# A change to a kernel

A Trainium2 kernel in Tile. Each change is traced through the code before it is run; then its result is given, and at the end why.

## The inputs

From the reference program:

~~~python
D_MODEL = 1024
BATCH = 1
SEQ = 512
DEPTH = 2
N_Q_HEADS = 8
N_KV_HEADS = 2
HEAD_DIM = 64
Q_GROUP = N_Q_HEADS // N_KV_HEADS
WINDOW = 128
BLOCK = 128
ROPE_THETA = 500000.0
ROT_DIM = HEAD_DIM // 4
ATTN_WIDTH = N_Q_HEADS * HEAD_DIM
KV_WIDTH = N_KV_HEADS * HEAD_DIM
NEG_INF = -1e30
CONV_WIDTH = D_MODEL // 2
CONV_K = 3
SSM_WIDTH = D_MODEL // 2
SSM_GROUP = 16
SSM_GROUPS = SSM_WIDTH // SSM_GROUP
SSM_STATE = 64
DT_MIN = 1e-3
DT_MAX = 1e-1
N_BRANCH = 3
GATE_WIDTH = N_BRANCH * D_MODEL
FFN_HIDDEN = -(-8 * D_MODEL // (3 * 256)) * 256
NORM_EPS = 1e-6
IN_SIZES = (ATTN_WIDTH, KV_WIDTH, KV_WIDTH, CONV_WIDTH, CONV_WIDTH, CONV_WIDTH, SSM_WIDTH, GATE_WIDTH)
IN_COLS = sum(IN_SIZES)
IN_SPLITS = tuple(int(v) for v in np.cumsum(IN_SIZES)[:-1])
kernel_name = "hybrid_gated_swa_conv_s5_block"
~~~

The reference program's inputs, by name, type and shape:

~~~text
x: float32 [1, 512, 1024]
norm_mix: float32 [2, 1024]
w_in: float32 [2, 1024, 5888]
b_gate: float32 [2, 3072]
attn_sinks: float32 [2, 8]
w_attn_o: float32 [2, 512, 1024]
conv_w: float32 [2, 3, 512]
w_conv_o: float32 [2, 512, 1024]
ssm_a_re: float32 [2, 32, 64]
ssm_a_im: float32 [2, 32, 64]
ssm_b_re: float32 [2, 32, 64, 16]
ssm_b_im: float32 [2, 32, 64, 16]
ssm_c_re: float32 [2, 32, 16, 64]
ssm_c_im: float32 [2, 32, 16, 64]
ssm_d: float32 [2, 512]
ssm_log_dt: float32 [2, 32]
w_ssm_glu: float32 [2, 512, 512]
w_ssm_o: float32 [2, 512, 1024]
w_mix_o: float32 [2, 1024, 1024]
norm_ffn: float32 [2, 1024]
w_ffn_in: float32 [2, 1024, 5632]
w_ffn_out: float32 [2, 2816, 1024]
norm_final: float32 [1024]
~~~

## The kernel

This version passes the check below.

~~~python
from contextlib import ExitStack
import numpy as np
import concourse.bass as bass
import concourse.tile as tile
from concourse import mybir
from concourse._compat import with_exitstack
F32 = mybir.dt.float32
F32R = mybir.dt.float32r
I32 = mybir.dt.int32
AF = mybir.ActivationFunctionType
ALU = mybir.AluOpType
PSUM = bass.MemoryType.PSUM
P = 128
D = 1024
S = 512
DEPTH = 2
KT = D // P
NH = 8
NKV = 2
HD = 64
NB = S // P
ROT = 16
HALF = ROT // 2
THETA = 500000.0
CW = 512
GRP = 16
NSTATE = 64
TJ = 4
NCK = S // TJ
FFN = 2816
EPS = 1e-6
SSM_AT = [
    (1, 2, 13, 15, 18, 22, 31),
    (14, 15, 17, 19, 22, 26, 32),
    (18, 19, 22, 24, 27, 30, 33),
    (23, 24, 27, 29, 31, 34, 35),
]
TAB_AT = [(0, 3), (20, 21)]
ATT_AT, ATT_LAG = (0, 1, 3, 5, 7), 4
FGROUPS = [(0, 6), (6, 12), (12, 18), (18, 22)]
NPLAIN = 5
NF = FFN // P
HS = S // 2
OFF_K, OFF_V, OFF_CB, OFF_CC, OFF_CX, OFF_U, OFF_G = 512, 640, 768, 1280, 1792, 2304, 2816
V_NM, V_NF, V_BG, V_CW, V_SD, V_SK, V_LEN = 0, 8, 16, 40, 52, 56, 64
V_FIN = DEPTH * V_LEN
V_ALL = V_FIN + 8
@with_exitstack
def hybrid_kernel(ctx, tc, xin, wst, wsp, vec, ssp, ssb, sbt, cst, out):
    nc = tc.nc
    V, A, T = nc.vector, nc.scalar, nc.tensor
    cp = ctx.enter_context(tc.tile_pool(name="cp", bufs=1))
    wp = ctx.enter_context(tc.tile_pool(name="wp", bufs=3))
    up = ctx.enter_context(tc.tile_pool(name="up", bufs=1))
    sp = ctx.enter_context(tc.tile_pool(name="sp", bufs=2))
    ps = ctx.enter_context(tc.tile_pool(name="ps", bufs=1, space=PSUM))
    dr = ctx.enter_context(tc.tile_pool(name="dr", bufs=1, space=bass.MemoryType.DRAM))
    NU2 = 60
    NHI, NLO, NRAW = 6, 5, 5
    EARLY, AHEAD, FETCHED = 6, 48, 2
    def u2(shape, dt=F32, name="u2"):
        return up.tile(shape, dt, tag="u2", bufs=NU2, name=name)
    def mmps(shape, name):
        return ps.tile(shape, F32, tag="mm", bufs=4, name=name)
    def auxps(shape, name):
        return ps.tile(shape, F32, tag="aux", bufs=4, name=name)
    def small(shape, name, dt=F32, bufs=2):
        return sp.tile(shape, dt, tag=name, bufs=bufs, name=name)
    vecs = cp.tile([P, V_ALL], F32, name="vecs")
    csts = cp.tile([P, 4 * P + NB * ROT + 2 * GRP], F32, name="csts")
    mask = csts[:, 0 : 3 * P]
    ident = csts[:, 3 * P : 4 * P]
    rope = csts[:, 4 * P : 4 * P + NB * ROT].rearrange("p (n two e) -> p n two e", n=NB, two=2)
    same_h = csts[:, 4 * P + NB * ROT :].rearrange("p (g h) -> p g h", g=2)
    ones = cp.tile([P, P], F32, name="ones")
    nc.gpsimd.memset(ones, 1.0)
    A.activation(small([P, 1], "warm"), ones[:, 0:1], AF.Square)
    pwarm = mmps([P, P], "pwarm")
    for _ in range(9):
        T.matmul(pwarm, ones, ones, start=True, stop=True)
    items = []
    def plan(*sizes):
        for n in sizes:
            items.append((plan.chunks, n))
            plan.chunks += 1
    plan.chunks = 0
    pairs = 0
    for l in range(DEPTH):
        plan(*[1024] * 22)
        for b in range(3):
            plan(*([1024] * KT + [S] * 12 if b == 2 else [1024] * 2 + [S, 1024] * 6 + [S] * 2))
        plan(*[1024] * KT)
        for f0, f1 in FGROUPS:
            for f in range(f0, f1):
                if f < NPLAIN:
                    plan(1024, 1024)
                else:
                    items.append((pairs, None))
                    pairs += 1
            per = 8 // (f1 - f0)
            plan(*[per * (f1 - f0) * P] * (8 // per))
    plan(1024)
    ready = []
    loaded = [0]
    raws = []
    def wraw(name="raw", dt=F32):
        return wp.tile([P, 1024], dt, tag="raw", bufs=NRAW, name=name)
    def whi(name="whi", dt=F32R):
        return wp.tile([P, 1024], dt, tag="whi", bufs=NHI, name=name)
    def wlo(name="wlo", dt=F32R):
        return wp.tile([P, 1024], dt, tag="wlo", bufs=NLO, name=name)
    def fetch_chunk(queue=nc.sync, parts=1):
        i, n = items[loaded[0]]
        loaded[0] += 1
        if n is None:
            r1, r2, h4 = wraw("r1"), wraw("r2"), u2([P, S], F32R, "h4")
            nc.sync.dma_start(r2, wsp[i, :, 1024:2048])
            nc.gpsimd.dma_start(h4, wsp[i, :, 2048 : 2048 + S])
            nc.gpsimd.dma_start(r2, wsp[i, :, 2048:3072], accum_op=ALU.add)
            nc.sync.dma_start(r1, wsp[i, :, 0:1024])
            raws.append((i, r1, r2, h4))
            return None
        if loaded[0] > EARLY:
            hi = whi()
            nc.gpsimd.dma_start(hi[:, :n], wst[i, :, :n])
            raws.append((i, n, hi))
            return None
        raw = wraw()
        n //= parts
        cuts = [slice(j * n, (j + 1) * n) for j in range(parts)]
        for c in cuts:
            dma = queue.dma_start(raw[:, c], wst[i, :, c])
        raws.append((raw, cuts))
        return dma
    def lo_of(lo, raw, hi):
        V.tensor_tensor(out=lo, in0=raw, in1=hi.bitcast(F32), op=ALU.subtract)
        return lo
    def rest_of(lo, hi, src):
        A.activation(lo, hi.bitcast(F32), AF.Copy, scale=-1.0)
        nc.gpsimd.dma_start(lo, src, accum_op=ALU.add)
        return lo
    fetched = [0]
    def item_steps():
        if not raws:
            fetch_chunk()
        got = raws.pop(0)
        while sum(1 + (len(x) > 3) for x in raws) < fetched[0] and loaded[0] < len(items):
            fetch_chunk()
        if len(got) == 2:
            raw, cuts = got
            hi, lo = whi(), wlo()
            for c in cuts:
                A.copy(hi[:, c], raw[:, c])
                yield
                lo_of(lo[:, c], raw[:, c], hi[:, c])
                yield
            ready.append((cuts[-1].stop * 3 // P, (hi, lo)))
            return
        if len(got) == 3:
            i, n, hi = got
            lo = wlo()
            rest_of(lo[:, :n], hi[:, :n], wst[i, :, :n])
            ready.append((n * 3 // P, (hi, lo)))
            yield
            return
        i, r1, r2, h4 = got
        a, b = slice(0, S), slice(S, 2 * S)
        p4 = (h4, rest_of(u2([P, S], F32R, "l4"), h4, wsp[i, :, 2048 : 2048 + S]))
        yield
        h1 = whi("h1")
        A.copy(h1, r1)
        r3 = wraw("r3")
        V.tensor_tensor(out=r3[:, a], in0=r2[:, a], in1=r1[:, a], op=ALU.add)
        yield
        V.tensor_tensor(out=r3[:, b], in0=r3[:, a], in1=r1[:, b], op=ALU.add)
        yield
        h2 = whi("h2")
        A.copy(h2, r2)
        p1 = (h1, lo_of(wlo("l1"), r1, h1))
        yield
        h3 = whi("h3")
        A.copy(h3, r3)
        p2 = (h2, lo_of(wlo("l2"), r2, h2))
        yield
        p3 = (h3, lo_of(wlo("l3"), r3, h3))
        part = lambda p, c: (p[0][:, c], p[1][:, c])
        ready.append((44,
            dict(a11=part(p1, a), a12=part(p1, b), s1=part(p2, a), s3=part(p2, b),
                 s2=part(p3, a), s4=part(p3, b), a22=part(p4, a))
        ))
        yield
    def load_chunk():
        for _ in item_steps():
            pass
    feeding = []
    def feed(steps=1000):
        while steps and sum(n for n, _ in ready) < AHEAD and (feeding or raws or loaded[0] < len(items)):
            if not feeding:
                feeding.append(item_steps())
            if next(feeding[0], "end") == "end":
                feeding.pop()
            steps -= 1
    def take():
        while not ready:
            feed(1)
        return ready.pop(0)[1]
    def chunk():
        w = take()
        feed()
        return w
    def mm3(o, w, x, start, stop, more=False):
        (wh, wl), (xh, xl) = w, x
        for i, (a, b) in enumerate(((wh, xh), (wh, xl), (wl, xh))):
            T.matmul(o, a, b, start=start and i == 0, stop=stop and i == 2, skip_group_check=more)
    def gemm(o, w, kcols, xs):
        n = len(xs)
        for k in range(n):
            c = kcols(k)
            mm3(o, (w[0][:, c], w[1][:, c]), xs[k], k == 0, k == n - 1)
    def split(src, scale, shape=(P, S), hi=None, lo=None, on_v=False):
        if hi is None:
            hi, lo = u2(list(shape), F32R, "hi"), u2(list(shape), F32R, "lo")
        if scale is None:
            A.copy(hi, src)
            V.tensor_tensor(out=lo, in0=src, in1=hi.bitcast(F32), op=ALU.subtract)
        else:
            if on_v:
                V.tensor_scalar(out=hi, in0=src, scalar1=scale, scalar2=None, op0=ALU.mult)
            else:
                A.activation(hi, src, AF.Copy, scale=scale)
            V.scalar_tensor_tensor(
                out=lo, in0=src, scalar=scale, in1=hi.bitcast(F32), op0=ALU.mult, op1=ALU.subtract
            )
        return hi, lo
    def norm_accumulate(x, ssum, n=S):
        sq = u2([P, n], F32, "sq")
        A.activation(sq, x, AF.Square)
        if ssum is None:
            return sq
        V.tensor_tensor(out=ssum, in0=ssum, in1=sq, op=ALU.add)
        return ssum
    def norm_steps(ssum, got, n=NB, bank=auxps):
        pm = bank([P, n], "pm")
        parts = ssum if isinstance(ssum, list) else [ssum]
        for i in range(n):
            for j, part in enumerate(parts):
                T.matmul(
                    pm[:, i : i + 1], part[:, i * P : (i + 1) * P], ones[:, 0:1],
                    start=j == 0, stop=j == len(parts) - 1,
                )
        ms = small([P, n], "n_ms")
        V.tensor_scalar(out=ms, in0=pm, scalar1=1.0 / D, scalar2=EPS, op0=ALU.mult, op1=ALU.add)
        half = small([P, n], "n_half", I32)
        V.tensor_scalar(out=half, in0=ms.bitcast(I32), scalar1=1, scalar2=None, op0=ALU.logical_shift_right)
        y0 = small([P, n], "n_y0", I32)
        V.tensor_scalar(out=y0, in0=half, scalar1=-1.0, scalar2=float(0x5F3759DF), op0=ALU.mult, op1=ALU.add)
        hs = small([P, n], "n_hs")
        V.tensor_scalar(out=hs, in0=ms, scalar1=-0.5, scalar2=None, op0=ALU.mult)
        y = y0.bitcast(F32)
        for it in range(3):
            t = small([P, n], f"n_t{it}")
            V.tensor_tensor(out=t, in0=y, in1=y, op=ALU.mult)
            V.tensor_tensor(out=t, in0=t, in1=hs, op=ALU.mult)
            yn = small([P, n], f"n_y{it + 1}")
            V.scalar_tensor_tensor(out=yn, in0=t, scalar=1.5, in1=y, op0=ALU.add, op1=ALU.mult)
            y = yn
        yield
        pr = bank([P, n * P], "pr")
        for i in range(n):
            T.transpose(pr[:, i * P : (i + 1) * P], y[:, i : i + 1].to_broadcast([P, P]), ident)
        got += [y, pr]
        yield
    def broadcast_of(pr, want_r2=False):
        rb = u2([P, S], F32, "rb")
        A.copy(rb, pr)
        r2 = None
        if want_r2:
            r2 = u2([P, S], F32, "r2")
            V.tensor_tensor(out=r2, in0=rb, in1=rb, op=ALU.mult)
        return rb, r2
    def vcol(l, base, i):
        return vecs[:, l * V_LEN + base + i : l * V_LEN + base + i + 1]
    def ts(out, in0, s1, s2, o0, o1=None):
        if s2 is None:
            V.tensor_scalar(out=out, in0=in0, scalar1=s1, scalar2=None, op0=o0)
        else:
            V.tensor_scalar(out=out, in0=in0, scalar1=s1, scalar2=s2, op0=o0, op1=o1)
        return out
    def tt(out, a, b, op):
        V.tensor_tensor(out=out, in0=a, in1=b, op=op)
        return out
    def stt(out, a, s, b, o0, o1):
        V.scalar_tensor_tensor(out=out, in0=a, scalar=s, in1=b, op0=o0, op1=o1)
        return out
    KC = lambda k: slice(k * P, (k + 1) * P)
    PARTS = [(g2, j) for g2 in range(2) for j in range(TJ)]
    def rows_of_part(g2, j):
        return slice((g2 * TJ + j) * GRP, (g2 * TJ + j + 1) * GRP)
    xt = [u2([P, S], F32, "x") for _ in range(KT)]
    fetch_chunk(nc.scalar, 2)
    for k in range(KT):
        nc.sync.dma_start(xt[k], xin[:, k])
        if k == 0:
            nc.sync.dma_start(vecs, vec)
        if k == 3:
            fetch_chunk()
    xg = []
    first = item_steps()
    with tc.manual_schedule(engines={mybir.EngineType.DVE, mybir.EngineType.Activation}):
        for k in range(KT):
            if k == 4:
                load_chunk()
                third = fetch_chunk()
            if k < 2:
                next(first)
            xg.append(split(xt[k], vcol(0, V_NM, k), on_v=k < 4))
            if k < 2:
                next(first)
            if k == 1:
                next(first, None)
    with tc.issue_after(third.ins):
        nc.sync.dma_start(csts, cst)
    def u_products(ssum):
        pus, got = [auxps([P, S], "pu") for _ in range(4)], []
        norm = norm_steps(ssum, got, bank=mmps)
        for kk in range(4):
            w = chunk()
            for k2 in range(2):
                k = 2 * kk + k2
                for o in range(4):
                    c = slice(k2 * S + o * P, k2 * S + (o + 1) * P)
                    mm3(pus[o], (w[0][:, c], w[1][:, c]), xg[k], k == 0, k == KT - 1)
                if k == 5:
                    next(norm)
        return pus, norm, got
    b_cs = []
    def u_evacuated(pus, norm, got):
        b_cs.append(wraw("b_c").rearrange("p (i q h) -> p i q h", i=4, q=16))
        nc.sync.dma_start(b_cs[-1], ssb[:, len(b_cs) - 1])
        next(norm)
        rb, r2 = broadcast_of(got[1], True)
        uts = []
        for o in range(4):
            if o % 2 == 0:
                both = wraw("uts").rearrange("p (o q c) -> p o q c", o=2, q=4)
            u = u2([P, TJ, NCK], F32, "uperm")
            tt(
                u.rearrange("p j c -> p c j"), pus[o].rearrange("p (c j) -> p c j", j=TJ),
                rb.rearrange("p (c j) -> p c j", j=TJ), ALU.mult,
            )
            ut = both[:, o % 2]
            for g2, jr in PARTS:
                nc.sync.dma_start(ut[rows_of_part(g2, jr)], u[g2::2, TJ - 1 - jr])
            uts.append(ut)
        return uts, got[0], rb, r2
    def q_products(pq, ws, kks, ns):
        for kk in kks:
            for n in ns:
                for k in (2 * kk, 2 * kk + 1):
                    c = slice((k % 2) * S, (k % 2) * S + S)
                    mm3(
                        pq[n], [xg[k][i][:, n * P : (n + 1) * P] for i in range(2)],
                        [ws[kk][i][:, c] for i in range(2)], k == 0, k == KT - 1,
                    )
    def first_products(ssum):
        u = u_products(ssum)
        pq, ws = [mmps([P, S], "pqb") for _ in range(NB - 1)], [chunk()]
        q_products(pq, ws, [0], range(NB - 1))
        u = u_evacuated(*u)
        ws.append(chunk())
        q_products(pq, ws, [1], range(NB - 1))
        pq.append(mmps([P, S], "pqb"))
        q_products(pq, ws, [0, 1], [NB - 1])
        return u + ((pq, ws),)
    fetched[0] = FETCHED
    ssum = None
    for k in range(KT):
        ssum = norm_accumulate(xt[k], ssum)
    uts, rcol, rb, r2, qprod = first_products(ssum)
    NQ = 16
    LQ = DEPTH * NQ
    sspt = cp.tile([P, 3, LQ], F32, name="sspt")
    with tc.issue_after(third.ins):
        nc.sync.dma_start(sspt, ssp)
    hb = cp.tile([P, DEPTH, 24], F32, name="hb")
    sink8 = cp.tile([P, DEPTH, NH], F32, name="sink8")
    for l in range(DEPTH):
        ts(sink8[:, l], vecs[:, l * V_LEN + V_SK : l * V_LEN + V_SK + NH], 8.0, None, ALU.mult)
        ts(hb[:, l], vecs[:, l * V_LEN + V_BG : l * V_LEN + V_BG + 24], 0.5, None, ALU.mult)
    _n = [0]
    def tiny(dt=F32, shape=(P, LQ)):
        _n[0] += 1
        return cp.tile(list(shape), dt, name=f"ssm_c{_n[0]}")
    def tmp(dt=F32, shape=(P, LQ)):
        return sp.tile(list(shape), dt, tag="ssm_tmp", bufs=8, name="ssm_tmp")
    MAGIC = 12582912.0
    def round_of(x, factor):
        k = tmp()
        ts(k, x, factor, MAGIC, ALU.mult, ALU.add)
        k2 = tmp()
        ts(k2, k, MAGIC, None, ALU.subtract)
        return k2
    def exp_of(x0):
        x = ts(tmp(), x0, -87.0, 88.0, ALU.max, ALU.min)
        k = round_of(x, 1.4426950408889634)
        f = stt(tmp(), k, -0.693359375, x, ALU.mult, ALU.add)
        f = stt(tmp(), k, 2.12194440e-4, f, ALU.mult, ALU.add)
        p = ts(tmp(), f, 1.0 / 5040, None, ALU.mult)
        q = tmp()
        for c in (1.0 / 720, 1.0 / 120, 1.0 / 24, 1.0 / 6, 0.5, 1.0):
            stt(q, p, c, f, ALU.add, ALU.mult)
            p, q = q, p
        e = ts(q, k, 127.0, 8388608.0, ALU.add, ALU.mult)
        ei = sp.tile([P, LQ], I32, tag="ssm_ei", bufs=1, name="ssm_ei")
        V.tensor_copy(ei, e)
        o = tiny()
        stt(o, p, 1.0, ei.bitcast(F32), ALU.add, ALU.mult)
        return o
    def sincos_of(y):
        k = round_of(y, 1.0 / (2 * np.pi))
        c1 = 6.28125
        c2 = 0.0019350051879882812
        c3 = 2 * np.pi - c1 - c2
        r = stt(tmp(), k, -c1, y, ALU.mult, ALU.add)
        r = stt(tmp(), k, -c2, r, ALU.mult, ALU.add)
        r = stt(tmp(), k, -c3, r, ALU.mult, ALU.add)
        h = ts(tmp(), r, 0.5, None, ALU.mult)
        h2 = tt(tmp(), h, h, ALU.mult)
        fact = [1.0]
        for i in range(1, 15):
            fact.append(fact[-1] * i)
        def poly(n0):
            cs = [(-1) ** i / fact[2 * i + n0] for i in range(7)]
            p = ts(tmp(), h2, cs[6], None, ALU.mult)
            for i in range(5, 0, -1):
                p = stt(tmp(), p, cs[i], h2, ALU.add, ALU.mult)
            return p, cs[0]
        p, c0 = poly(1)
        s = stt(tiny(), p, c0, h, ALU.add, ALU.mult)
        p, c0 = poly(0)
        c = ts(tiny(), p, c0, None, ALU.add)
        return double_angle(c, s)
    def double_angle(c, s):
        s2 = stt(tiny(), s, 2.0, c, ALU.mult, ALU.mult)
        t = tt(tmp(), s, s, ALU.mult)
        c2 = ts(tiny(), t, -2.0, 1.0, ALU.mult, ALU.add)
        return c2, s2
    a_re, a_im, logdt = sspt[:, 0], sspt[:, 1], sspt[:, 2]
    dt = exp_of(logdt)
    er = exp_of(tt(tiny(), a_re, dt, ALU.mult))
    c1_, s1_ = sincos_of(tt(tiny(), a_im, dt, ALU.mult))
    pw = cp.tile([P, 2, TJ + 1, LQ], F32, name="pw")
    V.memset(pw[:, 0, 0], 1.0)
    V.memset(pw[:, 1, 0], 0.0)
    tt(pw[:, 0, 1], er, c1_, ALU.mult)
    tt(pw[:, 1, 1], er, s1_, ALU.mult)
    for lo_, hi_, by in ((2, 3, 1), (3, 5, 2)):
        n = hi_ - lo_
        dst = [pw[:, i, lo_:hi_] for i in range(2)]
        src = [pw[:, i, lo_ - by : hi_ - by] for i in range(2)]
        m = [pw[:, i, by : by + 1].to_broadcast([P, n, LQ]) for i in range(2)]
        t1 = sp.tile([P, 4, LQ], F32, tag="pw_t1", bufs=1, name="pw_t1")
        t2 = sp.tile([P, 4, LQ], F32, tag="pw_t2", bufs=1, name="pw_t2")
        tt(t1[:, :n], src[0], m[0], ALU.mult)
        tt(t2[:, :n], src[1], m[1], ALU.mult)
        tt(dst[0], t1[:, :n], t2[:, :n], ALU.subtract)
        tt(t1[:, :n], src[0], m[1], ALU.mult)
        tt(t2[:, :n], src[1], m[0], ALU.mult)
        tt(dst[1], t1[:, :n], t2[:, :n], ALU.add)
    den = tt(tmp(), a_re, a_re, ALU.mult)
    d2 = tt(tmp(), a_im, a_im, ALU.mult)
    den = tt(tmp(), den, d2, ALU.add)
    rden = tiny()
    V.reciprocal(rden, den)
    nre = ts(tiny(), pw[:, 0, 1], -1.0, None, ALU.add)
    nim = pw[:, 1, 1]
    f_re, f_im = tiny(), tiny()
    t = tt(tmp(), nre, a_re, ALU.mult)
    t2 = tt(tmp(), nim, a_im, ALU.mult)
    t = tt(tmp(), t, t2, ALU.add)
    tt(f_re, t, rden, ALU.mult)
    t = tt(tmp(), nim, a_re, ALU.mult)
    t2 = tt(tmp(), nre, a_im, ALU.mult)
    t = tt(tmp(), t, t2, ALU.subtract)
    tt(f_im, t, rden, ALU.mult)
    cph, sph = c1_, s1_
    r4 = er
    for _ in range(2):
        cph, sph = double_angle(cph, sph)
        r4 = tt(tiny(), r4, r4, ALU.mult)
    pf = cp.tile([P, 2, TJ, LQ], F32, name="pf")
    fb = [f.unsqueeze(1).to_broadcast([P, TJ, LQ]) for f in (f_re, f_im)]
    p1 = [pw[:, i, 1 : TJ + 1] for i in range(2)]
    t1 = sp.tile([P, TJ, LQ], F32, tag="pw_t1", bufs=1, name="pw_t1")
    t2 = sp.tile([P, TJ, LQ], F32, tag="pw_t2", bufs=1, name="pw_t2")
    tt(t1, p1[0], fb[0], ALU.mult)
    tt(t2, p1[1], fb[1], ALU.mult)
    tt(pf[:, 0], t1, t2, ALU.subtract)
    tt(t1, p1[0], fb[1], ALU.mult)
    tt(t2, p1[1], fb[0], ALU.mult)
    tt(pf[:, 1], t1, t2, ALU.add)
    pft = auxps([P, 2, P], "pft")
    for i in range(2):
        T.transpose(pft[:, i], pf[:, i].rearrange("p j q -> p (j q)"), ident)
    pfs = cp.tile([P, 2, P], F32, name="pfs")
    A.copy(pfs, pft)
    pfd = dr.tile([TJ, DEPTH, NQ, 2, 2, NSTATE], F32, name="pfd")
    nc.sync.dma_start(pfd.rearrange("j l q i g s -> (j l q) (i g s)"), pfs.rearrange("p i n -> p (i n)"))
    bd = cp.tile([P, 2, NQ, 2, GRP], F32, name="bd")
    nc.gpsimd.memset(bd, 0.0)
    kpad = cp.tile([P, 2, 2 * TJ - 1, GRP], F32, name="kpad")
    nc.gpsimd.memset(kpad, 0.0)
    def cplx(o_re, o_im, a, b, t1, t2):
        tt(t1, a[0], b[0], ALU.mult)
        tt(t2, a[1], b[1], ALU.mult)
        tt(o_re, t1, t2, ALU.subtract)
        tt(t1, a[0], b[1], ALU.mult)
        tt(t2, a[1], b[0], ALU.mult)
        tt(o_im, t1, t2, ALU.add)
    def cplx_apart(o, a, b, shape, neg_im=False):
        t = u2([P, 2] + shape[1:], F32, "apt")
        t1, t2 = t[:, 0], t[:, 1]
        for i in range(2):
            tt(t1, a[0], b[i], ALU.mult)
            tt(t2, a[1], b[1 - i], ALU.mult)
            for g2 in range(2):
                rows = slice(g2 * 64, g2 * 64 + 64)
                if i == 0:
                    tt(o[0][rows, :, g2], t1[rows], t2[rows], ALU.subtract)
                elif neg_im:
                    stt(o[1][rows, :, g2], t1[rows], -1.0, t2[rows], ALU.mult, ALU.subtract)
                else:
                    tt(o[1][rows, :, g2], t1[rows], t2[rows], ALU.add)
    def ssm_params(l, store):
        qs = slice(l * NQ, (l + 1) * NQ)
        b_c = b_cs[l]
        fb = [f[:, qs].unsqueeze(2).to_broadcast([P, NQ, GRP]) for f in (f_re, f_im)]
        cplx_apart([bd[:, 0], bd[:, 1]], [b_c[:, 0], b_c[:, 1]], fb, [P, NQ, GRP])
        store.append(b_c)
    def ssm_tables(l, half, store):
        nq = NQ // 2
        qs = slice(l * NQ + half * nq, l * NQ + (half + 1) * nq)
        tc_, tn_ = (wraw("tab").rearrange("p (q c) -> p q c", q=nq) for _ in range(2))
        store.append((tc_, tn_))
        V.memset(tc_[:, :, 0:1], 1.0)
        V.memset(tn_[:, :, 0:1], 0.0)
        c, s = cph[:, qs], sph[:, qs]
        n = 1
        while n < NCK:
            t1 = u2([P, nq, NCK // 2], F32, "tabt")[:, :, :n]
            t2 = u2([P, nq, NCK // 2], F32, "tabt")[:, :, :n]
            ang = [v.unsqueeze(2).to_broadcast([P, nq, n]) for v in (c, s)]
            cplx(tc_[:, :, n : 2 * n], tn_[:, :, n : 2 * n], [tc_[:, :, :n], tn_[:, :, :n]], ang, t1, t2)
            n *= 2
            if n < NCK:
                s2, c2, t = small([P, nq], "ph_s"), small([P, nq], "ph_c"), small([P, nq], "ph_t")
                stt(s2, s, 2.0, c, ALU.mult, ALU.mult)
                tt(t, s, s, ALU.mult)
                ts(c2, t, -2.0, 1.0, ALU.mult, ALU.add)
                c, s = c2, s2
            if n == NCK // 2:
                yield
        yield
    def ssm_octet(l, o, ut, store, yso):
        b_c = store[0]
        bt, pt = u2([P, 2, 4, NSTATE], F32, "bt"), u2([P, 4, 2, NSTATE], F32, "pt")
        nc.sync.dma_start(bt, sbt[:, l, :, 4 * o : 4 * o + 4])
        for g2, j in PARTS:
            nc.sync.dma_start(
                pt[rows_of_part(g2, j)],
                pfd[j, l, 4 * o : 4 * o + 4, :, g2].unsqueeze(0).to_broadcast([GRP, 4, 2, NSTATE]),
            )
        qs = slice(4 * o, 4 * o + 4)
        q0 = l * NQ + 4 * o
        shape = [P, 4, TJ, GRP]
        apart = [P, 4, 2, TJ, GRP]
        flat = lambda x, q: x[:, q].rearrange("p g j h -> p (g j h)")
        def powers(j0):
            return [
                pw[:, i, j0 : j0 + TJ, q0 : q0 + 4].rearrange("p j q -> p q j").unsqueeze(3).to_broadcast(shape)
                for i in range(2)
            ]
        cl = [u2(apart, F32, "cl") for _ in range(2)]
        vt = [u2([P, 4, 2, NSTATE], F32, "vt") for _ in range(2)]
        for t in cl + vt:
            V.memset(t, 0.0)
        cplx_apart(
            cl, [b_c[:, 2 + i, qs].unsqueeze(2).to_broadcast(shape) for i in range(2)], powers(0), shape, neg_im=True
        )
        yield
        cplx_apart(vt, [bt[:, i] for i in range(2)], [pt[:, :, i] for i in range(2)], [P, 4, NSTATE])
        yield
        pk = auxps([P, 2, TJ, GRP], "pk")
        for i in range(2):
            for q in range(4):
                T.matmul(
                    pk.rearrange("p g j h -> p (g j h)")[32 * q : 32 * q + 32],
                    bd[:, i, 4 * o + q].rearrange("p g h -> p (g h)"), flat(cl[i], q), start=i == 0, stop=i == 1,
                )
        stt(kpad[:, :, TJ - 1], same_h, vcol(l, V_SD, o), pk[:, :, 0], ALU.mult, ALU.add)
        A.copy(kpad[:, :, TJ:], pk[:, :, 1:])
        kd = dr.tile([2, GRP, 4, 2, (2 * TJ - 1) * GRP], F32, tag="kd", bufs=2, name="kd")
        nc.sync.dma_start(
            kd.rearrange("g h q e n -> q (g h) (e n)"), kpad.rearrange("p g j h -> p (g j h)")
        )
        mt = u2([P, 4, 2, TJ * GRP], F32, "mt")
        for g2, jr in PARTS:
            nc.sync.dma_start(
                mt[rows_of_part(g2, jr)],
                kd[g2, :, :, :, jr * GRP : (jr + TJ) * GRP],
            )
        yield
        pv = [auxps([P, 4, NCK], "pvv") for _ in range(2)]
        for i in range(2):
            for q in range(4):
                T.matmul(pv[i][:, q], vt[i][:, q].rearrange("p g s -> p (g s)"), ut[:, q], start=True, stop=True)
        tab = store[1 + o // 2]
        qt = slice((o % 2) * 4, (o % 2) * 4 + 4)
        tcs = [tab[i][:, qt] for i in range(2)]
        s4 = lambda name: u2([P, 4, NCK], F32, name)
        rt, w, t1, t2 = s4("s_r"), s4("s_w"), s4("s_t"), s4("s_t")
        A.copy(rt, r4[:, q0 : q0 + 4].unsqueeze(2).to_broadcast([P, 4, NCK]))
        V.memset(rt[:, :, 0:1], 0.0)
        z = [s4("s_z"), s4("s_z")]
        f2 = lambda x: x.rearrange("p q c -> p (q c)")
        for i in range(2):
            tt(t1, pv[i], tcs[0], ALU.mult)
            tt(t2, pv[1 - i], tcs[1], ALU.mult)
            tt(w, t1, t2, ALU.subtract if i else ALU.add)
            V.tensor_tensor_scan(
                out=f2(z[i]), data0=f2(rt), data1=f2(w), initial=0.0, op0=ALU.mult, op1=ALU.add
            )
        xs = [s4("s_x"), s4("s_x")]
        cplx(xs[0], xs[1], z, tcs, t1, t2)
        yield
        py = auxps([P, 4, NCK], "py")
        yj = u2([P, 4, NCK], F32, "yj")
        for q in range(4):
            T.matmul(py[:, q], mt[:, q].rearrange("p g n -> p (g n)"), ut[:, q], start=True, stop=False)
            for i in range(2):
                T.matmul(
                    py[:, q, 1:NCK], flat(cl[i], q), xs[i][:, q, 0 : NCK - 1], start=False, stop=(i == 1),
                )
        A.copy(yj, py)
        yd = u2([P, S], F32, "yd")
        for g2, j in PARTS:
            nc.sync.dma_start(yd[g2::2, j * NCK : (j + 1) * NCK], yj[rows_of_part(g2, j)])
        yield
        y2 = u2([P, S], F32, "y2")
        A.activation(y2, yd, AF.Square)
        ts(y2, y2, 0.044715, 1.0, ALU.mult, ALU.add)
        tt(y2, y2, yd, ALU.mult)
        A.activation(y2, y2, AF.Tanh, scale=float(np.sqrt(2.0 / np.pi)))
        stt(yd, y2, 1.0, yd, ALU.add, ALU.mult)
        yield
        yso[o] = (yd, split(yd, 0.5))
        yield
    def ssm_layer(l, uts, yso):
        store = []
        ssm_params(l, store)
        yield
        octets = [ssm_octet(l, o, uts[o], store, yso) for o in range(4)]
        tabs = [ssm_tables(l, half, store) for half in range(2)]
        for t in range(max(SSM_AT[3]) + 1):
            for half in range(2):
                if t in TAB_AT[half]:
                    next(tabs[half])
            for o in range(4):
                if t in SSM_AT[o]:
                    next(octets[o])
            yield
    def turn(t_, n, nh):
        cs = rope[:, n, 0].unsqueeze(1).to_broadcast([P, nh, HALF])
        sn = rope[:, n, 1].unsqueeze(1).to_broadcast([P, nh, HALF])
        ta, tb = small([P, nh, HALF], f"ro_a{nh}"), small([P, nh, HALF], f"ro_b{nh}")
        td, te = small([P, nh, HALF], f"ro_c{nh}"), small([P, nh, HALF], f"ro_d{nh}")
        h1, h2 = t_[:, :, 0:HALF], t_[:, :, HALF:ROT]
        tt(ta, h1, cs, ALU.mult)
        tt(tb, h2, sn, ALU.mult)
        tt(td, h2, cs, ALU.mult)
        tt(te, h1, sn, ALU.mult)
        tt(h1, ta, tb, ALU.subtract)
        tt(h2, td, te, ALU.add)
        return t_.rearrange("p h d -> p (h d)")
    def q_rows(n, pq):
        q = u2([P, NH, HD], F32, "qr")
        A.activation(q, pq.rearrange("p (h d) -> p h d", d=HD), AF.Copy, scale=rcol[:, n : n + 1])
        return turn(q, n, NH)
    def kv_rows(n, pkv, vs):
        k_ = u2([P, 2 * NKV, HD], F32, "kr")
        r = rcol[:, n : n + 1]
        kin = pkv[:, 0:P].rearrange("p (h d) -> p h d", d=HD)
        for dup in range(2):
            A.activation(k_.rearrange("p (h two) d -> p h two d", two=2)[:, :, dup], kin, AF.Copy, scale=r)
        A.activation(vs[:, n], pkv[:, P : 2 * P], AF.Copy, scale=r)
        return turn(k_, n, 2 * NKV)
    def attention(l, n, qkf, vs, kt, ot):
        pq = auxps([P, 4, P], "pq")
        for j in range(4):
            T.transpose(pq[:, j], qkf[0][:, j * P : (j + 1) * P], ident)
        qt = split(pq, None, shape=(P, 4, P))
        pk = auxps([P, NKV, P], "pkt")
        for j in range(NKV):
            T.transpose(pk[:, j], qkf[1][:, j * P : (j + 1) * P], ident)
        toks = slice(n * P, (n + 1) * P)
        ko = slice((n % 2) * P, (n % 2) * P + P)
        split(pk, None, hi=kt[0][:, :, ko], lo=kt[1][:, :, ko])
        keys = slice(0, P) if n == 0 else slice(0, 2 * P)
        msk = mask[:, (n % 2) * P : (n % 2) * P + 256]
        yield
        def scores(k):
            st = [u2([P, 2, 256], F32, "st") for _ in range(2)]
            m8 = small([P, 4], "at_m")
            pS = [auxps([P, 2, 256], "pS") for _ in range(2)]
            for hp in range(2):
                for i, (a, b) in enumerate(((0, 0), (0, 1), (1, 0))):
                    for par in range(2):
                        rows = slice(64 * par, 64 * par + 64)
                        T.matmul(
                            pS[par][:, hp, keys], qt[a][rows, 2 * k + hp], kt[b][rows, k, keys],
                            start=i == 0, stop=i == 2,
                        )
            c = l * V_LEN + V_SK + 4 * k
            for h in range(4):
                V.tensor_tensor_reduce(
                    out=st[h // 2][:, h % 2, keys], in0=pS[h // 2][:, h % 2, keys], in1=msk[:, keys], scale=1.0,
                    scalar=sink8[:, l, 4 * k + h : 4 * k + h + 1], op0=ALU.add, op1=ALU.max,
                    accum_out=m8[:, h : h + 1],
                )
            sink = vecs[:, c : c + 4]
            nm = small([P, 4], "at_nm")
            ts(nm, m8, -0.125, None, ALU.mult)
            es = small([P, 4], "at_es")
            tt(es, sink, nm, ALU.add)
            A.activation(es, es, AF.Exp)
            rs = small([P, 4], "at_rs")
            for h in range(4):
                s_ = st[h // 2][:, h % 2, keys]
                A.activation(s_, s_, AF.Exp, scale=0.125, bias=nm[:, h : h + 1], accum_out=rs[:, h : h + 1])
            tt(rs, rs, es, ALU.add)
            V.reciprocal(rs, rs)
            for h in range(4):
                s_ = st[h // 2][:, h % 2, keys]
                A.activation(s_, s_, AF.Copy, scale=rs[:, h : h + 1])
            return st
        def turned(st):
            pts = []
            for kb in range(1 if n == 0 else 2):
                pT = auxps([P, 4, P], "pT")
                for h in range(4):
                    T.transpose(pT[:, h], st[h // 2][:, h % 2, kb * P : (kb + 1) * P], ident)
                pt = u2([P, 4, P], F32, "pt")
                A.copy(pt, pT)
                pts.append(pt)
            return pts
        def values(k, pts):
            po = auxps([P, 2, P], "po")
            for kb, pt in enumerate(pts):
                v = vs[:, n if kb == n % 2 else n - 1, k * HD : (k + 1) * HD]
                for par in range(2):
                    T.matmul(
                        po[64 * par : 64 * par + 64], v, pt[:, 2 * par : 2 * par + 2],
                        start=kb == 0, stop=kb == len(pts) - 1,
                    )
            for j in range(2):
                split(po[:, j], None, hi=ot[2 * k + j][0][:, toks], lo=ot[2 * k + j][1][:, toks])
        st0 = scores(0)
        yield
        st1 = scores(1)
        pt0 = turned(st0)
        yield
        values(0, pt0)
        pt1 = turned(st1)
        yield
        values(1, pt1)
        yield
    for l in range(DEPTH):
        if l > 0:
            uts, rcol, rb, r2, qprod = first_products(ssum)
        yso = [None] * 4
        side = [ssm_layer(l, uts, yso)]
        def aside():
            for g in list(side):
                if next(g, "end") == "end":
                    side.remove(g)
        def run(units):
            for _ in units:
                aside()
        pq, ws = qprod
        for kk in (2, 3):
            ws.append(chunk())
            q_products(pq, ws, [kk], range(NB))
            for _ in range(2):
                aside()
        qrs = [q_rows(n, pq[n]) for n in range(NB)]
        wkv = [chunk(), chunk()]
        vs = u2([P, NB, P], F32, "vs")
        kt = [u2([P, NKV, 2 * P], F32R, f"kt{i}") for i in range(2)]
        ot = [(u2([P, S], F32R, "oth"), u2([P, S], F32R, "otl")) for _ in range(4)]
        blocks = []
        for n in range(NB):
            pkv = auxps([P, 256], "pkv")
            for k in range(KT):
                c = slice((k % 4) * 256, (k % 4) * 256 + 256)
                mm3(
                    pkv, [xg[k][i][:, n * P : (n + 1) * P] for i in range(2)],
                    [wkv[k // 4][i][:, c] for i in range(2)], k == 0, k == KT - 1,
                )
            blocks.append(attention(l, n, [qrs[n], kv_rows(n, pkv, vs)], vs, kt, ot))
        def attention_layer():
            for t in range(3 * ATT_LAG + ATT_AT[-1] + 1):
                for n in range(NB):
                    if t - ATT_LAG * n in ATT_AT:
                        next(blocks[n])
                yield
        cv = []
        def conv_units():
            for m in range(4):
                pc = []
                for i in range(3):
                    w = chunk()
                    p_ = mmps([P, S], "pc")
                    gemm(p_, w, KC, xg)
                    pc.append(p_)
                    if i < 2:
                        yield
                z = u2([P, S], F32, "cz")
                tt(z, pc[0], r2, ALU.mult)
                tt(z, pc[1], z, ALU.mult)
                y = u2([P, S], F32, "cy")
                A.activation(y, z, AF.Copy, scale=vcol(l, V_CW, 2 * 4 + m))
                stt(y[:, 1:], z[:, : S - 1], vcol(l, V_CW, 4 + m), y[:, 1:], ALU.mult, ALU.add)
                stt(y[:, 2:], z[:, : S - 2], vcol(l, V_CW, m), y[:, 2:], ALU.mult, ALU.add)
                tt(y, pc[2], y, ALU.mult)
                tt(y, y, rb, ALU.mult)
                cv.append(split(y, None))
                yield
        merged = [None] * KT
        mg = [None] * KT
        def gate(b, m):
            pg = mmps([P, S], "pg")
            gemm(pg, chunk(), KC, xg)
            g = u2([P, S], F32, "g")
            tt(g, pg, rb, ALU.mult)
            A.activation(g, g, AF.Tanh, scale=0.5, bias=hb[:, l, b * 8 + m : b * 8 + m + 1])
            return g
        def project(b, m, op, g):
            py = mmps([P, S], "py")
            gemm(py, chunk(), KC, op)
            if merged[m] is None:
                merged[m] = u2([P, S], F32, "merged")
                stt(merged[m], g, 1.0, py, ALU.add, ALU.mult)
                return
            gv, pv = g, py
            if b == 2:
                gv = g.rearrange("p (c j) -> p c j", j=TJ)
                pv = py.rearrange("p (j c) -> p c j", j=TJ)
            stt(gv, gv, 1.0, pv, ALU.add, ALU.mult)
            tt(merged[m], merged[m], g, ALU.add)
            if b == 2:
                mg[m] = split(merged[m], 0.5)
        def branch_units(b, op):
            before = None
            for m in range(KT + 1):
                g = gate(b, m) if m < KT else None
                if before is not None:
                    project(b, m - 1, op, before)
                    yield
                before = g
        g2 = []
        def gate_units():
            for m in range(KT):
                g2.append(gate(2, m))
                yield
        side.insert(0, attention_layer())
        run(conv_units())
        run(branch_units(1, cv))
        run(branch_units(0, ot))
        run(gate_units())
        while side:
            aside()
        gl = []
        for m in range(4):
            pz = mmps([P, S], "pz")
            gemm(pz, chunk(), KC, [y[1] for y in yso])
            sg = u2([P, S], F32, "sg")
            A.activation(sg, pz, AF.Tanh, scale=0.5)
            stt(sg, sg, 1.0, yso[m][0], ALU.add, ALU.mult)
            gl.append(split(sg, 0.25))
        for m in range(KT):
            project(2, m, gl, g2[m])
        xres, xg2, ssum = [], [], None
        for m in range(KT):
            w = chunk()
            px = mmps([P, S], "px")
            gemm(px, w, lambda k: slice(k * P, (k + 1) * P), mg)
            xo = u2([P, S], F32, "xres")
            nc.sync.dma_start(xo, (xin if l == 0 else xspill)[:, m])
            tt(xo, xo, px, ALU.add)
            xres.append(xo)
            xg2.append(split(xo, vcol(l, V_NF, m)))
            ssum = norm_accumulate(xo, ssum)
        rs_ = []
        norm2 = norm_steps(ssum, rs_)
        last_layer = l == DEPTH - 1
        if not last_layer:
            xspill = dr.tile([P, KT, S], F32, name="xspill")
        xg, ssum = [], None
        ops = []
        def halves_steps():
            for j in range(KT // 2):
                h1, h2 = u2([P, S], F32, "h1"), u2([P, S], F32, "h2")
                for h, k in ((h1, j), (h2, j + KT // 2)):
                    stt(h, xres[k], vcol(l, V_NF, k), rb2, ALU.mult, ALU.mult)
                yield
                b11, b12, b21, b22 = h1[:, :HS], h1[:, HS:], h2[:, :HS], h2[:, HS:]
                t12, t34 = u2([P, 2, HS], F32, "t12"), u2([P, 2, HS], F32, "t34")
                tt(t12[:, 0], b11, b12, ALU.subtract)
                stt(t12[:, 1], t12[:, 0], -1.0, b22, ALU.mult, ALU.subtract)
                tt(t34[:, 0], b22, b12, ALU.subtract)
                stt(t34[:, 1], t12[:, 1], -1.0, b21, ALU.mult, ALU.subtract)
                yield
                first = u2([P, 2, HS], F32R, "b11")
                A.copy(first[:, 0], b11)
                tt(first[:, 1], b11, first[:, 0].bitcast(F32), ALU.subtract)
                parts = []
                for t in (h2.rearrange("p (a c) -> p a c", a=2), t12, t34):
                    hi, lo = split(t, None, shape=(P, 2, HS))
                    parts += [(hi[:, i], lo[:, i]) for i in range(2)]
                    yield
                b21_, b22_, t1, t2, t3, t4 = parts
                ops.append(dict(b11=(first[:, 0], first[:, 1]), b21=b21_, b22=b22_, t1=t1, t2=t2, t3=t3, t4=t4))
                yield
        def hidden(ga, ub, hid):
            tt(ga, ga, ub, ALU.mult)
            hid.append(split(ga, None))
        def plain_tile(f, hid):
            pg, pu = mmps([P, S], "pfg"), mmps([P, S], "pfu")
            for p_ in (pg, pu):
                w = chunk()
                gemm(p_, w, KC, xg2)
                if f == 0:
                    next(norm2)
                yield
            if f == 0:
                nonlocal_rb.append(broadcast_of(rs_[1])[0])
            r = nonlocal_rb[0]
            ga, ub = u2([P, S], F32, "ga"), u2([P, S], F32, "ub")
            tt(ga, pg, r, ALU.mult)
            A.activation(ga, ga, AF.Silu)
            tt(ub, pu, r, ALU.mult)
            hidden(ga, ub, hid)
            yield
        def pair_tile(hid, beside):
            w = take()
            pb, pc, pd = mmps([P, HS], "pb"), mmps([P, HS], "pc"), auxps([P, 2, HS], "pd")
            ga, ub = u2([P, 2, HS], F32, "ga"), u2([P, 2, HS], F32, "ub")
            def product(o, a, b, start=True):
                n = len(ops)
                for k in range(n):
                    c = KC(k)
                    mm3(o, (w[a][0][:, c], w[a][1][:, c]), ops[k][b], start and k == 0, k == n - 1, more=not start)
                for g in list(beside):
                    if next(g, "end") == "end":
                        beside.remove(g)
                feed(2)
            product(pb, "a11", "b11")
            A.copy(ga[:, 0], pb)
            product(pd[:, 0], "a12", "b21")
            product(pd[:, 1], "s1", "t1")
            A.copy(ub[:, 1], pd[:, 1])
            product(pb, "s2", "t2", start=False)
            A.copy(ga[:, 1], pb)
            product(pc, "a22", "t4")
            A.copy(ub[:, 0], pc)
            product(pd[:, 1], "s4", "b22", start=False)
            product(pb, "s3", "t3", start=False)
            def evacuated():
                flat = lambda x: x.rearrange("p a c -> p (a c)")
                tt(ga, ga, pd, ALU.add)
                A.activation(ga, ga, AF.Silu)
                yield
                stt(ub, pb.unsqueeze(1).to_broadcast([P, 2, HS]), -1.0, ub, ALU.mult, ALU.subtract)
                yield
                hidden(flat(ga), flat(ub), hid)
                yield
            return evacuated()
        nonlocal_rb = []
        beside = []
        for gi, (f0, f1) in enumerate(FGROUPS):
            hid = []
            for f in range(f0, f1):
                if f < NPLAIN:
                    for _ in plain_tile(f, hid):
                        if f == 0 and nonlocal_rb:
                            rb2 = nonlocal_rb[0]
                            prep = halves_steps()
                        elif f > 0:
                            for _ in range(3):
                                next(prep, None)
                    continue
                if f == NPLAIN:
                    for _ in prep:
                        pass
                ev = pair_tile(hid, beside)
                for g in beside:
                    for _ in g:
                        pass
                beside = [ev]
            for g in beside:
                for _ in g:
                    pass
            beside = []
            nk = f1 - f0
            last = gi == len(FGROUPS) - 1
            per = 8 // nk
            wos = []
            def ffn_out(m, toks, ssum):
                px = mmps([P, toks.stop - toks.start], "pfo")
                j = m % per * nk
                gemm(
                    px, wos[m // per], lambda k: slice((j + k) * P, (j + k + 1) * P),
                    [[v[i][:, toks] for i in range(2)] for v in hid],
                )
                xm = xres[m][:, toks]
                tt(xm, xm, px, ALU.add)
                if not last:
                    return None
                if not last_layer:
                    nc.sync.dma_start(xspill[:, m], xm)
                    xg.append(split(xm, vcol(l + 1, V_NM, m)))
                if last_layer and toks.start and m == 0:
                    return [ssum, norm_accumulate(xm, None, toks.stop - toks.start)]
                return norm_accumulate(xm, ssum, toks.stop - toks.start)
            if not (last and last_layer):
                for m in range(KT):
                    if m % per == 0:
                        wos.append(chunk())
                    ssum = ffn_out(m, slice(0, S), ssum)
                continue
            halves = [slice(0, S // 2), slice(S // 2, S)]
            rs_ = [[], []]
            for m in range(KT):
                if m % per == 0:
                    wos.append(chunk())
                ssum = ffn_out(m, halves[0], ssum)
            def outputs(toks, r, on_v):
                pr = r[1]
                rb = u2([P, S // 2], F32, "rbo")
                A.copy(rb, pr)
                for m in list(range(2 * on_v, KT, 2)) + list(range(0, 2 * on_v, 2)):
                    y = u2([P, 2, S // 2], F32, "yout")
                    for j in range(2):
                        g = vecs[:, V_FIN + m + j : V_FIN + m + j + 1]
                        if m < 2 * on_v:
                            stt(y[:, j], xres[m + j][:, toks], g, pr, ALU.mult, ALU.mult)
                        else:
                            A.activation(y[:, j], xres[m + j][:, toks], AF.Copy, scale=g)
                            nc.gpsimd.tensor_tensor(out=y[:, j], in0=y[:, j], in1=rb, op=ALU.mult)
                    nc.sync.dma_start(out[:, m : m + 2, toks], y)
            norm0 = norm_steps(ssum, rs_[0], NB // 2)
            ssum = None
            for m in range(KT - 1, -1, -1):
                if m == per - 1:
                    wos[0] = chunk()
                ssum = ffn_out(m, halves[1], ssum)
                if m in (KT - 1, KT - 4):
                    next(norm0)
            outputs(halves[0], rs_[0], 1)
            for _ in norm_steps(ssum, rs_[1], NB // 2):
                pass
            outputs(halves[1], rs_[1], 3)
def _perm():
    o = np.arange(4)[:, None, None]
    h = np.arange(GRP)[None, :, None]
    g = np.arange(8)[None, None, :]
    return ((8 * o + g) * GRP + h).reshape(-1)
def _pkc(w, c0, c1):
    k = w.shape[0] // P
    return w[:, c0:c1].reshape(k, P, c1 - c0).transpose(1, 0, 2).reshape(P, -1)
def _tiles(i, l, f):
    w = i["w_ffn_in"][l]
    return [_pkc(w, c + f * P, c + (f + 1) * P) for c in (0, FFN)]
def _pairs(i):
    st = np.zeros((DEPTH * (NF - NPLAIN), P, 3072), np.float32)
    for n in range(st.shape[0]):
        g, u = _tiles(i, n // (NF - NPLAIN), NPLAIN + n % (NF - NPLAIN))
        (a11, a12), (a21, a22) = ((w[:, :S], w[:, S:]) for w in (g, u))
        st[n] = np.concatenate([a11, a12, a21, a11, a22, a21], 1)
    return st
def _weights(i):
    pm = _perm()
    chunks = []
    for l in range(DEPTH):
        w = i["w_in"][l]
        wu = w[:, OFF_U : OFF_U + CW][:, pm]
        for kk in range(4):
            chunks.append(_pkc(wu[kk * 256 : (kk + 1) * 256], 0, CW))
        for kk in range(4):
            chunks.append(_pkc(w[kk * 256 : (kk + 1) * 256], 0, 512))
        for kk in range(2):
            chunks.append(_pkc(w[kk * 512 : (kk + 1) * 512], OFF_K, OFF_K + 256))
        for m in range(4):
            for off in (OFF_CC, OFF_CX, OFF_CB):
                chunks.append(_pkc(w, off + m * P, off + (m + 1) * P))
        wg = i["w_ssm_glu"][l][pm][:, pm]
        outs = {0: i["w_attn_o"][l], 1: i["w_conv_o"][l], 2: i["w_ssm_o"][l][pm]}
        for b in (1, 0, 2):
            gates = [_pkc(w, OFF_G + b * D + m * P, OFF_G + b * D + (m + 1) * P) for m in range(KT)]
            outp = [_pkc(outs[b], m * P, (m + 1) * P) for m in range(KT)]
            if b == 2:
                chunks += gates + [_pkc(wg, m * P, (m + 1) * P) for m in range(4)] + outp
            else:
                chunks.append(gates[0])
                for m in range(KT - 1):
                    chunks += [gates[m + 1], outp[m]]
                chunks.append(outp[KT - 1])
        for m in range(KT):
            chunks.append(_pkc(i["w_mix_o"][l], m * P, (m + 1) * P))
        fo = i["w_ffn_out"][l]
        for f0, f1 in FGROUPS:
            for f in range(f0, min(f1, NPLAIN)):
                chunks += _tiles(i, l, f)
            rows = fo[f0 * P : f1 * P]
            per = 8 // (f1 - f0)
            for m in range(0, KT, per):
                chunks.append(np.concatenate([_pkc(rows, (m + j) * P, (m + j + 1) * P) for j in range(per)], 1))
    chunks.append(chunks[-4])
    st = np.zeros((len(chunks), P, 1024), np.float32)
    for n, c in enumerate(chunks):
        st[n, :, : c.shape[1]] = c
    return st
def _layout(i):
    a = {}
    a["xin"] = np.ascontiguousarray(i["x"][0].T.reshape(KT, P, S).transpose(1, 0, 2))
    a["wst"] = _weights(i)
    a["wsp"] = _pairs(i)
    pm = _perm()
    vec = np.zeros((P, V_ALL), np.float32)
    for l in range(DEPTH):
        b = l * V_LEN
        vec[:, b + V_NM : b + V_NM + 8] = i["norm_mix"][l].reshape(KT, P).T
        vec[:, b + V_NF : b + V_NF + 8] = i["norm_ffn"][l].reshape(KT, P).T
        vec[:, b + V_BG : b + V_BG + 24] = i["b_gate"][l].reshape(24, P).T
        vec[:, b + V_CW : b + V_CW + 12] = i["conv_w"][l].reshape(12, P).T
        vec[:, b + V_SD : b + V_SD + 4] = i["ssm_d"][l].reshape(4, P).T
        vec[:, b + V_SK : b + V_SK + 8] = i["attn_sinks"][l].reshape(NKV, 2, 2).transpose(0, 2, 1).reshape(1, NH)
    vec[:, V_FIN:] = i["norm_final"].reshape(KT, P).T
    a["vec"] = vec
    ssp = np.zeros((P, 3, DEPTH * 16), np.float32)
    for n, name in enumerate(("ssm_a_re", "ssm_a_im")):
        ssp[:, n] = i[name].reshape(DEPTH, 16, 2, NSTATE).transpose(2, 3, 0, 1).reshape(P, -1)
    ld = np.repeat(i["ssm_log_dt"].reshape(DEPTH, 16, 2, 1), NSTATE, axis=3)
    ssp[:, 2] = ld.transpose(2, 3, 0, 1).reshape(P, -1)
    a["ssp"] = ssp
    ssb = np.zeros((P, DEPTH, 4, 16, GRP), np.float32)
    for n, name in enumerate(("ssm_b_re", "ssm_b_im")):
        ssb[:, :, n] = i[name].reshape(DEPTH, 16, 2, NSTATE, GRP).transpose(2, 3, 0, 1, 4).reshape(P, DEPTH, 16, GRP)
    for n, name in enumerate(("ssm_c_re", "ssm_c_im")):
        ssb[:, :, 2 + n] = i[name].reshape(DEPTH, 16, 2, GRP, NSTATE).transpose(2, 4, 0, 1, 3).reshape(P, DEPTH, 16, GRP)
    a["ssb"] = ssb
    sbt = np.zeros((2, TJ, GRP, DEPTH, 2, 16, NSTATE), np.float32)
    for n, name in enumerate(("ssm_b_re", "ssm_b_im")):
        sbt[:, :, :, :, n] = i[name].reshape(DEPTH, 16, 2, NSTATE, GRP).transpose(2, 4, 0, 1, 3)[:, None]
    a["sbt"] = sbt.reshape(P, DEPTH, 2, 16, NSTATE)
    q = np.arange(P)[:, None]
    kj = np.arange(P)[None, :]
    own, before = (np.where(ok, 0.0, -8e30).astype(np.float32) for ok in (kj <= q, kj > q))
    mask = np.concatenate([own, before, own], 1)
    inv = (np.float32(THETA) ** (-np.arange(0, ROT, 2, dtype=np.float32) / np.float32(ROT))).astype(np.float32)
    ang = (np.arange(S, dtype=np.float32)[:, None] * inv[None, :]).astype(np.float64)
    rope = np.stack([np.cos(ang), np.sin(ang)], 1).astype(np.float32)
    rope = rope.reshape(NB, P, 2, HALF).transpose(1, 0, 2, 3).reshape(P, -1)
    same = np.tile(np.eye(2 * GRP, dtype=np.float32), (4, 1))
    a["cst"] = np.concatenate([mask, np.eye(P, dtype=np.float32), rope, same], 1)
    return a
def kernel(**inputs):
    import concourse.bacc as bacc
    from concourse.bass_utils import run_bass_kernel_spmd
    arrays = _layout({k: np.asarray(v) for k, v in inputs.items()})
    nc = bacc.Bacc("TRN2", target_bir_lowering=False, num_devices=1)
    args = [
        nc.dram_tensor(n, arrays[n].shape, F32, kind="ExternalInput").ap()
        for n in ("xin", "wst", "wsp", "vec", "ssp", "ssb", "sbt", "cst")
    ]
    args.append(nc.dram_tensor("out", (P, KT, S), F32, kind="ExternalOutput").ap())
    with tile.TileContext(nc, schedule_with_timeline_sim=True) as tc:
        hybrid_kernel(tc, *args)
    r = run_bass_kernel_spmd(nc, [arrays], core_ids=[0])
    o = r.results[0]["out"]
    return np.ascontiguousarray(o.transpose(1, 0, 2).reshape(D, S).T)[None]
~~~

## The check

Each version is built for the chip and then run in the instruction-level simulator with its race detector on. The run must end, and the outputs must be finite and agree with the reference within bounds. A version can fail by a data race, a semaphore race, a deadlock, NaN or inf, wrong values, a read of memory that it has not written, or a refusal by the build. The simulator fills memory that was never written with NaN and refuses most reads of bytes that still belong to an earlier tile. Tile gives a tile its slot at its first write; tiles of one tag take their slots in the order in which the code first writes them, while other ready work may be reordered; a deadlock over slots is found when the kernel is built.

## Change 1, to the kernel above

~~~diff
--- before.py
+++ after.py
@@ -56,7 +56,7 @@
     ps = ctx.enter_context(tc.tile_pool(name="ps", bufs=1, space=PSUM))
     dr = ctx.enter_context(tc.tile_pool(name="dr", bufs=1, space=bass.MemoryType.DRAM))
     NU2 = 60
-    NHI, NLO, NRAW = 6, 5, 5
+    NHI, NLO, NRAW = 7, 5, 4
     EARLY, AHEAD, FETCHED = 6, 48, 2
     def u2(shape, dt=F32, name="u2"):
         return up.tile(shape, dt, tag="u2", bufs=NU2, name=name)
~~~

### Trace

1. The diff has one hunk with one line. `NHI` goes 6 to 7 (tag `whi`), `NLO` stays 5, and `NRAW` goes 5 to 4 (tag `raw`, tiles `[P, 1024]` F32). No index, shape, PSUM tag or semaphore line changes.

2. Space. A `whi` tile and a `raw` tile are each 1024 * 4 = 4096 bytes per partition. One slot is added and one removed, so pool `wp` stays at 16 slots, 65536 bytes. No growth; this closes.

3. `whi` with 7 slots. `whi()` is called in `fetch_chunk`, in `item_steps` and for h1, h2, h3. A seventh slot only lets a later first write start earlier. Every tile is written whole over the columns read: `hi[:, :n]` by the DMA, then `lo[:, :n]` by `rest_of`, and the matmuls index inside n. This closes.

4. `raw` at startup. Outside the pair items, `fetch_chunk` takes `wraw()` only while `loaded[0] > EARLY` is false, that is for chunks 1 to 6. Each such tile is read by `A.copy(hi[:, c], raw[:, c])` and by `lo_of`. Does a chunk need a later raw tile before it can be released? No: its two readers need only `whi` and `wlo` slots. With FETCHED = 2, about three are live, which fits in 4. This closes.

5. Other users of the tag are `wraw("b_c")`, `wraw("uts")`, `wraw("tab")`, and r1, r2, r3. The order of first writes in layer 0 is: b_c by the DMA `nc.sync.dma_start(b_cs[-1], ssb...)`; `both` for o = 0, 1; `both` for o = 2, 3; then at t = 0 in `ssm_layer` (TAB_AT[0] = (0, 3)) `V.memset(tc_[:, :, 0:1], 1.0)` and `V.memset(tn_[:, :, 0:1], 0.0)`. That is five tiles: b_c, both0, both1, tc_, tn_.

6. Is one of the first four released before tn_ needs its slot? Their last readers are:
 - b_c: octet 3's first step, t = 23, `cplx_apart(cl, [b_c[:, 2 + i, qs]...` with o = 3.
 - both0: octet 1's `py` matmul, which reads `ut[:, q]` in its fifth step, t = 22.
 - both1: octet 3's `py` matmul, t = 31.
 - tc_: octet 1's `cplx(xs[0], xs[1], z, tcs, t1, t2)`, t = 19.
 The former count of 5 was met exactly. With 4 slots, tn_ must wait for one of these.

7. Can any of those readers run without tn_? For tc_, the `cplx` call also reads tcs[1], which is tn_; and the doubling `cplx(tc_[:, :, n : 2 * n], tn_[...], ...)` reads tn_ as well. For both0 and both1, the `py` group continues with `xs[i]`, and xs comes from z and tcs, hence tn_; octet 1's PSUM group and its `ut` reads come after octet 0's tiles of the same tags.

8. b_c is the only one whose reader has no direct data path from tn_, so it needs its own test. Octet 3's `cl` tiles carry tag `u2`. First writes within `u2` keep code order, and before them stand the first `tabt` t1 and t2 of `ssm_tables`, plus octet 0's `s_t`: `tt(t2, pv[1 - i], tcs[1], ALU.mult)`. In `cplx` with n = 1, `tt(t2, a[1], b[1], ALU.mult)` reads `tn_[:, :, :1]` and is the first write of a `u2` tile. It waits on tn_, so every later `u2` first write waits, octet 3's `cl` at t = 23 included. Hence b_c is never released. The cycle closes: tn_ waits for a raw slot, b_c's release waits for `cl`, `cl` waits behind t2 in `u2`, and t2 waits for tn_.

9. Second half of the tables, t = 20: two more raw tiles after tab half 0 ends at t = 19. At that point b_c, both0 and both1 are live, which is 3 + 2 = 5 again. It is short by one too, but it lies behind step 8.

10. FFN pairs. `item_steps` pops a pair holding r1, r2. The while loop sees a pair counting 1 + 1 = 2, so with FETCHED = 2 it fetches the next pair's r1', r2' before `r3 = wraw("r3")`. Five raw tiles again. r3's first write `V.tensor_tensor(out=r3[:, a], in0=r2[:, a], in1=r1[:, a]...)` reads r1 and r2, so neither can be released first. r1' and r2' are consumed by the next item, whose own `h1` comes behind this item's h2, h3 in `whi`, and h3 copies r3. This is an independent second cycle, which the additional `whi` slot does not break.

11. Weighing. Space, operand legality and data values are untouched, and no race appears, since reuse waits for release. Two slot cycles are certain on every schedule. The layer 0 table tile tn_ is met first, then the pair items. Slot allocation takes place at build time, so the forecast is that the build reports a deadlock over the slots of tag `raw`.

Verdict before the run: it deadlocks (chance of passing: 2 in 100).

### Result

The version deadlocked.

~~~text
DeadlockException: Deadlock detected!
Tile tab_680 (needed by I-682, InstMemset from kernel.py::546) is waiting for a slot of tag 'raw' of pool 'wp' (bufs=4); all of that tag's slots are held by b_c_361, tab_679, uts_372, uts_393.
Tile ph_s_719 (needed by I-722, InstTensorScalarPtr from kernel.py::293) is waiting for a slot of tag 'ph_s' (without tag= or offset=, a tile's tag is its name) of pool 'sp' (bufs=2); all of that tag's slots are held by ph_s_691, ph_s_705.
Tile ph_c_720 (needed by I-724, InstTensorScalarPtr from kernel.py::287) is waiting for a slot of tag 'ph_c' (without tag= or offset=, a tile's tag is its name) of pool 'sp' (bufs=2); all of that tag's slots are held by ph_c_692, ph_c_706.
Tile pc_1063 (needed by I-1064, InstMatmult from kernel.py::214) is waiting for a slot of tag 'mm' of pool 'ps' (bufs=4); all of that tag's slots are held by pqb_335, pqb_336, pqb_337, pqb_437.
Tile whi_1220 (needed by I-1221, InstDMACopy from kernel.py::125) is waiting for a slot of tag 'whi' (without tag= or offset=, a tile's tag is its name) of pool 'wp' (bufs=7); all of that tag's slots are held by whi_1058, whi_1110, whi_1177, whi_641, whi_767, whi_881, whi_886.
Tile wlo_1222 (needed by I-1223, InstActivation from kernel.py::139) is waiting for a slot of tag 'wlo' (without tag= or offset=, a tile's tag is its name) of pool 'wp' (bufs=5); all of that tag's slots are held by wlo_1060, wlo_1112, wlo_1179, wlo_883, wlo_888.
If the tiles on a line above must be live at the same time, raise bufs= for their tag or give some of them another tag.
  line 1187, in kernel: with tile.TileContext(nc, schedule_with_timeline_sim=True) as tc:
~~~

## Trying a fix

Steps 5 to 8 found this: `tab_680` waits for tag `raw`, whose four slots are held by `b_c_361`, `tab_679`, `uts_372` and `uts_393`. Step 10 needs five as well. `NRAW` must be 5, its extra 4096 bytes partly offset by the rotary scratch; `NHI` stays 7.

~~~diff
--- before.py
+++ after.py
@@ -57,5 +57,5 @@
     dr = ctx.enter_context(tc.tile_pool(name="dr", bufs=1, space=bass.MemoryType.DRAM))
     NU2 = 60
-    NHI, NLO, NRAW = 7, 5, 4
+    NHI, NLO, NRAW = 7, 5, 5
     EARLY, AHEAD, FETCHED = 6, 48, 2
     def u2(shape, dt=F32, name="u2"):
@@ -673,6 +673,6 @@
         cs = rope[:, n, 0].unsqueeze(1).to_broadcast([P, nh, HALF])
         sn = rope[:, n, 1].unsqueeze(1).to_broadcast([P, nh, HALF])
-        ta, tb = small([P, nh, HALF], f"ro_a{nh}"), small([P, nh, HALF], f"ro_b{nh}")
-        td, te = small([P, nh, HALF], f"ro_c{nh}"), small([P, nh, HALF], f"ro_d{nh}")
+        ta, tb = small([P, nh, HALF], "ro_a", bufs=1), small([P, nh, HALF], "ro_b", bufs=1)
+        td, te = small([P, nh, HALF], "ro_c", bufs=1), small([P, nh, HALF], "ro_d", bufs=1)
         h1, h2 = t_[:, :, 0:HALF], t_[:, :, HALF:ROT]
         tt(ta, h1, cs, ALU.mult)
~~~

Five `raw` slots restore the count that both cycles need. Space is the new risk: pools `cp`, `wp`, `up` and `sp` come to about 213664 bytes with 17 `wp` slots, over 208 KiB. Sharing the four `ro_` tags with one slot each saves 2048 bytes and leaves about 1376. Each scratch tile is released by its own `turn`, so no cycle forms. Uncounted padding or constants remain a small risk. Chance of passing: 88 in 100.

The patched version passed the check.

The run confirms five `raw` slots beside seven `whi` slots; the patched version was not run on a chip. The patch cures the fault. It gives up the cut in `NRAW` and, between successive `turn` calls, the second scratch buffer's overlap. The byte sums come from the code: no run tested `NRAW` alone, so the need for the `ro_` hunk is not proven. One `u2` slot less would free 2048 bytes, untested.

## Why change 1 failed

A tag needs one slot for the tile being written and one for each earlier tile of the tag whose release waits on it, directly or through another tag's first-write order. In layer 0 that makes 1 + 4 = 5 for `raw`, and before the change `NRAW = 5` met it exactly.

The `uts` tiles are held in the same way as `b_c`: `vt` and `mt`, without which the matmuls that read `ut` cannot finish, are `u2` tiles behind the first `tabt` t2. That queue is read from the code and the first-write rule; the message has no `u2` line.

On a chip. The build stops while the instructions are being ordered, so no program exists and nothing reaches a chip.

The trace in hindsight. The forecast was right. Steps 5, 6 and 8 decided it: five first writes against four slots, with `b_c` held through the `u2` order behind t2. Recounted: the last reads at t = 23, 22, 31 and 19 hold.

Step 7 is false for `both1`: octets 2 and 3 take `tcs` from `store[2]`, the second half of the tables, so their `xs` does not come from the waiting `tn_`. Step 8 is therefore false where it calls `b_c` the only holder without a direct data path from `tn_`; `both1` is another, and it too is held through the `u2` order. Step 9 counts 3 + 2 = 5 correctly but does not test whether that shortage closes a cycle; no run tested it alone.

Step 10's second cycle holds in the code, though the message does not show it: r1 and r2 feed r3, and the next pair's tiles wait behind this item's h2 and h3. The patched version has five slots and neither of these faults.

To carry over. When a change lowers the slot count of a tag, list that tag's first writes in code order with each tile's last read, and check whether any holder's last read can happen before the waiting tile is written, including through the first-write order of other tags.
